# A change to a kernel

A Trainium2 kernel in Tile. Each change is traced through the code before it is run; then its result is given, and at the end why.

## The inputs

From the reference program:

~~~python
D_MODEL = 2048
BATCH = 1
SEQ = 256
DEPTH = 1
PLE_DIM = 256
BLK = 128
EPS = 1e-6
A_HEAD_DIM = 128
A_WIDTH = D_MODEL // 2
A_HEADS = A_WIDTH // A_HEAD_DIM
A_BRANCHES = ((128, 1), (512, 4), (2048, 16))
B_HEAD_DIM = 64
B_WIDTH = D_MODEL - A_WIDTH
B_HEADS = B_WIDTH // B_HEAD_DIM
B_GROUP = 8
B_KV_HEADS = B_HEADS // B_GROUP
B_WINDOW = 128
MIX_WIDTH = A_WIDTH + B_WIDTH
IN_COLS = 3 * A_WIDTH + B_WIDTH + 2 * B_KV_HEADS * B_HEAD_DIM
N_GROUPS = 4
EXPERTS_PER_GROUP = 8
N_EXPERTS = N_GROUPS * EXPERTS_PER_GROUP
TOP_K = 2
D_EXPERT = D_MODEL // 8
kernel_name = "hymba_dilated_sinkswa_hiermoe_ple"
_drawn_inputs = setup_inputs
def setup_inputs(seed: int = 0) -> dict:
    key = jax.random.key(seed)
    ks = jax.random.split(key, 20)
    def nrm(k, shape, scale):
        return jax.random.normal(k, shape, jnp.float32) * scale
    return {
        "x": nrm(ks[0], (BATCH, SEQ, D_MODEL), 1.0),
        "p": nrm(ks[1], (DEPTH, BATCH, SEQ, PLE_DIM), 1.0),
        "w_in": nrm(ks[2], (DEPTH, D_MODEL, IN_COLS), D_MODEL ** -0.5),
        "w_out": nrm(ks[3], (DEPTH, MIX_WIDTH, D_MODEL), MIX_WIDTH ** -0.5),
        "sinks": nrm(ks[4], (DEPTH, B_HEADS), 1.0),
        "g_mix": 1.0 + nrm(ks[5], (DEPTH, D_MODEL), 0.02),
        "g_moe": 1.0 + nrm(ks[6], (DEPTH, D_MODEL), 0.02),
        "g_ple": 1.0 + nrm(ks[7], (DEPTH, D_MODEL), 0.02),
        "g_final": 1.0 + nrm(ks[8], (D_MODEL,), 0.02),
        "w_grp": nrm(ks[9], (DEPTH, D_MODEL, N_GROUPS), D_MODEL ** -0.5),
        "b_grp": nrm(ks[10], (DEPTH, N_GROUPS), 0.01),
        "w_exp": nrm(ks[11], (DEPTH, D_MODEL, N_GROUPS, EXPERTS_PER_GROUP), D_MODEL ** -0.5),
        "b_exp": nrm(ks[12], (DEPTH, N_GROUPS, EXPERTS_PER_GROUP), 0.01),
        "w_gate": nrm(ks[13], (DEPTH, N_EXPERTS, D_MODEL, D_EXPERT), D_MODEL ** -0.5),
        "w_up": nrm(ks[14], (DEPTH, N_EXPERTS, D_MODEL, D_EXPERT), D_MODEL ** -0.5),
        "w_down": nrm(ks[15], (DEPTH, N_EXPERTS, D_EXPERT, D_MODEL), D_EXPERT ** -0.5),
        "w_ple": nrm(ks[16], (DEPTH, PLE_DIM, D_MODEL), PLE_DIM ** -0.5),
        "w_ple_gate": nrm(ks[17], (DEPTH, D_MODEL, D_MODEL), D_MODEL ** -0.5),
    }
def setup_inputs(seed=0):
    import zlib
    import numpy as np
    out = dict(_drawn_inputs(seed))
    spreads = {}
    factors = {'g_ple': 39.959, 'g_final': 8.194, 'b_grp': 5.384, 'b_exp': 4.703}
    for name, (base, spread) in spreads.items():
        noise = np.random.default_rng([zlib.crc32(name.encode()), seed]).standard_normal(out[name].shape)
        drawn = base * np.exp(spread * noise) if base else spread * noise
        out[name] = __import__('jax').numpy.asarray(drawn.astype(out[name].dtype))
    for name, factor in factors.items():
        out[name] = (out[name] * factor).astype(out[name].dtype)
    return out
~~~

## The kernel

This version passes the check below. Parts that the changes do not touch are left out, as marked.

~~~python
import math
import numpy as np
import concourse.bass as bass
import concourse.tile as tile
from concourse import bacc, bass_utils, mybir
from concourse._compat import with_exitstack
from concourse.masks import make_identity
F32 = mybir.dt.float32
F32R = mybir.dt.float32r
BF16 = mybir.dt.bfloat16
I32 = mybir.dt.int32
U32 = mybir.dt.uint32
AF = mybir.ActivationFunctionType
ALU = mybir.AluOpType
AX = mybir.AxisListType
PSUM = bass.MemoryType.PSUM
P = 128
S = 256
D = 2048
NT = 2
NC = D // P
IN_COLS = 4352
AH = 8
BH = 16
BP = BH // 2
NG = 4
EPG = 8
NE = NG * EPG
GW = 8
NL = GW + NE
DE = 256
CAP = 32
PLE = 256
EPS = 1e-6
BIG = 1.0e30
RUSH = ((0, 0, 0, 0, 0), (20, 20, 40, 20, 20))
CUT = (2, 4, 7, 8)
LAST = (1, 1)
UNITS = (((0, 1), (2, 3), (4, 5), (6, 7)), ((2, 3), (6, 7), (0, 1), (4, 5)))
W4 = 1
ON_V = (0, 1, 2, 3, 4)
CUT_G = (0, 4, 5, 6)
LOOK = 2
HURRY = 40
SECOND = (0, 1)
BLOCKS = ((0, 512), (512, 512), (1024, 512), (1536, 256), (1792, 256))
CHUNK = [b // P for b, _ in BLOCKS]
WARM = (1, 1)
START = (6, 8)
PACE = ((0,) + (2,) * 7, (0,) + (2,) * 7, (2, 4, 4, 4), (4, 3, 1, 0))
QA, KA, VA, QB, KB = 0, 1024, 2048, 3072, 4096
class Ring:
    def __init__(self, nc):
        self.nc, self.slots, self.turn = nc, [], 0
    def grow(self, pool, n):
        self.slots += [[self.turn + 0.5, pool] for _ in range(n)]
    def tile(self, shape, name, dtype=F32, keep=False):
        self.turn += 1
        slot = min(self.slots, key=lambda s: s[0])
        slot[0] = math.inf if keep else self.turn
        self.last = slot
        return slot[1].tile(shape, dtype, name=name, tag="w")
    def load(self, view, shape, name, keep=False):
        w = self.tile(shape, name, keep=keep)
        self.nc.sync.dma_start(w, view)
        return w
    def free(self, slots):
        for slot in slots:
            slot[0] = self.turn + 0.5
@with_exitstack
def layer(ctx, tc, T, out):
    nc = tc.nc
    V, A, G, PE = nc.vector, nc.scalar, nc.gpsimd, nc.tensor
# ... lines 74 to 76 left out
    const = ctx.enter_context(tc.tile_pool(name="const", bufs=1))
    ident = const.tile([P, P], F32, name="ident")
    ones = const.tile([P, P], F32, name="ones")
    eps = const.tile([P, 1], F32, name="eps")
    iota0 = const.tile([P, NE], F32, name="iota0")
    iota1 = const.tile([P, NE], F32, name="iota1")
    ones_b = const.tile([P, P], BF16, name="ones_b")
    triu_b = const.tile([P, P], BF16, name="triu_b")
    gmoe = const.tile([P, NC], F32, name="gmoe")
    gmoe_r = const.tile([P, NC], F32, name="gmoe_r")
    wcomb = const.tile([P, NT, NE], F32, name="wcomb")
    rank = const.tile([P, NT, NE], F32, name="rank")
    rstd1 = const.tile([P, NT], F32, name="rstd1")
    cnt_i = const.tile([P, 1], I32, name="cnt_i")
    sel = const.tile([P, P], F32, name="sel")
    brt = const.tile([P, NL], F32, name="brt")
    ss4 = const.tile([P, NT, 4], F32, name="ss4")
    hpool = ctx.enter_context(tc.tile_pool(name="hpool", bufs=1))
    h = hpool.tile([P, NT, D], F32, name="h")
    h_flat = h.rearrange("p t d -> p (t d)")
    ring1 = ctx.enter_context(tc.tile_pool(name="ring1", bufs=6))
# ... lines 98 to 100 left out
    mixed.grow(ctx.enter_context(tc.tile_pool(name="mixed", bufs=4, reuse_waits="tile")), 4)
    mix_hi, mix_lo = zip(*[[mixed.tile([P, NC // 2, S], "mixed", F32R) for _ in range(2)] for _ in range(2)][::-1])
    pool_mix = tc.tile_pool(name="mix", bufs=1, reuse_waits="tile")
    mix = pool_mix.__enter__()
    gmix = mix.tile([P, NC], F32, name="gmix")
    sink = mix.tile([P, BH], F32, name="sink")
    nsink = mix.tile([P, BH], F32, name="nsink")
    wr = mix.tile([P, NC * NL + 96 - NL], F32, name="wr")
    wr_v = wr[:, 0 : NC * NL].rearrange("p (b c n) -> p b c n", b=4, c=4)
    def rows4(v):
        return v.rearrange("(b p c) -> p b c", b=4, c=4)
# ... lines 112 to 115 left out
    first = [ring.tile([P, 4, 512], "w") for _ in range(4)]
    def load_x(b):
        cs = slice(b * 512, (b + 1) * 512)
        for t in range(NT):
            nc.sync.dma_start(h[:, t, cs], x[t * P : (t + 1) * P, cs])
    for b in range(4):
        load_x(b)
        nc.sync.dma_start(first[b], w_in_v[:, b, :, QB : QB + 512])
    G.dma_start(sink, T["sinks"].to_broadcast([P, BH]))
    G.dma_start(gmoe, T["g_moe"][0].rearrange("(p c) -> p c", c=NC))
    G.dma_start(gmoe_r.rearrange("p (b c) -> p b c", b=4), rows4(T["g_moe"][0]))
    G.dma_start(brt[:, 0:NG], T["b_grp"].to_broadcast([P, NG]))
    G.dma_start(brt[:, GW:NL], T["b_exp"].rearrange("o g e -> o (g e)").to_broadcast([P, NE]))
    V.memset(eps, EPS)
    V.memset(brt[:, NG:GW], -BIG)
    def router_setup():
        G.memset(wr[:, NC * NL :], 0.0)
        G.memset(wr_v[:, :, :, NG:GW], 0.0)
        for b in range(4):
            rows = slice(b * 512, (b + 1) * 512)
            nc.sync.dma_start(wr_v[:, b, :, 0:NG], T["w_grp"][0][rows].rearrange("(p c) g -> p c g", c=4))
            nc.sync.dma_start(wr_v[:, b, :, GW:NL], T["w_exp"][0][rows].rearrange("(p c) g e -> p c (g e)", c=4))
        triu = qkv.tile([P, P], F32, name="triu", tag="bias", bufs=4)
        G.memset(triu, 1.0)
        G.affine_select(triu, triu, [[1, P]], ALU.is_ge, 0.0, base=0, channel_multiplier=-1)
        G.iota(iota0, [[1, NE]], base=0, channel_multiplier=0, allow_small_or_imprecise_dtypes=True)
        G.iota(iota1, [[1, NE]], base=1, channel_multiplier=0, allow_small_or_imprecise_dtypes=True)
# ... lines 143 to 147 left out
        wv = wr_v.rearrange("p b c n -> p (b c) n")
        V.tensor_tensor(wv, wv, gmoe_r.unsqueeze(2).to_broadcast([P, NC, NL]), ALU.mult)
    pool_split = tc.tile_pool(name="split", bufs=4, reuse_waits="tile")
    split = pool_split.__enter__()
    pool_qkv = tc.tile_pool(name="qkv", bufs=1, reuse_waits="tile")
    qkv = pool_qkv.__enter__()
    pool_xn = tc.tile_pool(name="xn", bufs=1, side="right", reuse_waits="tile")
    xn = pool_xn.__enter__()
    xn_hi = xn.tile([P, NC, S], F32R, name="xn_hi")
    xn_lo = xn.tile([P, NC, S], F32R, name="xn_lo")
    pool_mm = tc.tile_pool(name="ps_mm", bufs=2, space=PSUM, reuse_waits="tile")
    ps_mm = pool_mm.__enter__()
    pool_at = tc.tile_pool(name="ps_at", bufs=1, space=PSUM, reuse_waits="tile")
    ps_at = pool_at.__enter__()
    dist = qkv.tile([P, 2 * P], F32, name="dist")
    nlc_a = qkv.tile([P, 2 * P], F32, name="nlc_a")
    nlc_b = qkv.tile([P, 2 * P], F32, name="nlc_b")
    def distance_tables():
        di = qkv.tile([P, 2 * P], I32, name="di", tag="bias", bufs=4)
        m4 = qkv.tile([P, 2 * P], I32, name="m4", tag="bias", bufs=4)
        cc = qkv.tile([P, 2 * P], F32, name="cc", tag="bias", bufs=4)
        tmp = qkv.tile([P, 2 * P], F32, name="tmp", tag="bias", bufs=4)
# ... lines 170 to 185 left out
    ssq = mix.tile([P, NT, 4], F32, name="ssq")
    rstd0 = mix.tile([P, NT], F32, name="rstd0")
    rb = qkv.tile([P, S], F32, name="rb")
    def x_block(b):
        h_v = h[:, :, b * 512 : (b + 1) * 512].rearrange("p t (q c) -> p t c q", c=4)
        for c in range(0, 4, 2):
            tp = ps_at.tile([P, 2, S], F32, name="tp", tag="S", bufs=2)
# ... lines 193 to 195 left out
            for k in range(2):
                n = 4 * b + c + k
                A.activation(xn_hi[:, n, :], tp[:, k, :], AF.Copy, scale=gmix[:, n : n + 1])
            for k in range(2):
                n = 4 * b + c + k
                V.scalar_tensor_tensor(
                    xn_lo[:, n, :], tp[:, k, :], gmix[:, n : n + 1], xn_hi[:, n, :].bitcast(F32), ALU.mult, ALU.subtract
                )
    def x_squares(b):
        for t in range(NT):
            jk = qkv.tile([P, 512], F32, name="jk", tag="tt", bufs=2)
            hb = h[:, t, b * 512 : (b + 1) * 512]
            if t:
                V.tensor_tensor_reduce(jk, hb, hb, 1.0, 0.0, ALU.mult, ALU.add, ssq[:, t, b : b + 1])
            else:
                A.activation(jk, hb, AF.Square, accum_out=ssq[:, t, b : b + 1])
    def input_factor():
        V.tensor_reduce(rstd0, ssq, AX.X, ALU.add)
        A.activation(rstd0, rstd0, AF.Sqrt, bias=eps, scale=1.0 / D)
        V.reciprocal(rstd0, rstd0)
    def input_factor_rows():
        tp = ps_at.tile([P, 2, S], F32, name="tp", tag="S", bufs=2)
        for t in range(NT):
            rc = qkv.tile([P, P], F32, name="rc", tag="bias", bufs=4)
            V.tensor_scalar(rc, ones, rstd0[:, t : t + 1], None, ALU.mult)
            PE.matmul(tp[:, 0, t * P : (t + 1) * P], rc, ident, start=(t == 0), stop=True, skip_group_check=True)
        V.tensor_copy(rb, tp[:, 0, :])
    def split_w(wv, n):
        wh = split.tile([P, 512], F32R, name="wh", tag="wh")
        wl = split.tile([P, 512], F32R, name="wl", tag="wl")
        with tc.high_priority(HURRY):
            A.activation(wh[:, :n], wv, AF.Copy)
            V.tensor_tensor(wl[:, :n], wv, wh[:, :n].bitcast(F32), ALU.subtract)
        return wh, wl
    def chunk(ps, c, whl, n, token_major):
        wh, wl = whl
        if token_major:
            for t in range(NT):
                o = ps[:, t * n : (t + 1) * n]
                xh = xn_hi[:, c, t * P : (t + 1) * P]
                xl = xn_lo[:, c, t * P : (t + 1) * P]
                PE.matmul(o, xh, wh[:, :n], start=(c == 0), stop=False, skip_group_check=True)
                PE.matmul(o, xh, wl[:, :n], start=False, stop=False, skip_group_check=True)
                PE.matmul(o, xl, wh[:, :n], start=False, stop=(c == NC - 1), skip_group_check=True)
        else:
            for f in range(n // P):
                o = ps[:, f * S : (f + 1) * S]
                fh = wh[:, f * P : (f + 1) * P]
                fl = wl[:, f * P : (f + 1) * P]
                PE.matmul(o, fh, xn_hi[:, c, :], start=(c == 0 and f % 2 == 0), stop=False, skip_group_check=True)
                PE.matmul(o, fh, xn_lo[:, c, :], start=False, stop=False, skip_group_check=True)
                PE.matmul(o, fl, xn_hi[:, c, :], start=False, stop=(c == NC - 1), skip_group_check=True)
    def load_columns(col, n, b0, nb):
        w = ring.tile([P, nb, 4, n], "w")
        for b in range(nb):
            nc.sync.dma_start(w[:, b], w_in_v[:, b0 + b, :, col : col + n])
        return w
    def projection(col, n, token_major, ws=(), ahead=()):
        ps = ps_mm.tile([P, 1024], F32, name="ps", tag="mm")
        nb = 512 // n
        ws = list(ws)
        ahead = list(ahead)
        for b0 in range(0, 4, nb):
            w = ws.pop(0) if ws else load_columns(col, n, b0, nb)
            for k in range(4 * nb):
                whl = ahead.pop(0) if ahead else split_w(w[:, k // 4, k % 4, :], n)
                chunk(ps, 4 * b0 + k, whl, n, token_major)
        return ps
    def scaled(dst, ps, scale):
        n = dst.shape[1]
        V.scalar_tensor_tensor(
            dst, ps, scale, rb.unsqueeze(1).to_broadcast([P, n, S]), ALU.mult, ALU.mult
        )
    kpad = qkv.tile([P, 2, 2, S], F32, name="kpad")
    vb = qkv.tile([P, NT, P], F32, name="vb")
    qb = qkv.tile([P, BP, S], F32, name="qb")
    with tc.manual_schedule():
        ps = ps_mm.tile([P, 1024], F32, name="ps", tag="mm")
        def cut(n):
            return split_w(first[n // 4][:, n % 4, :], 512)
        idle = ps_at.tile([P, 512], F32, name="idle", tag="O")
        for _ in range(START[0]):
            PE.matmul(idle[:, 0:P], ones, ones, start=True, stop=True)
        x_block(0)
        kv_w = [load_columns(KB, 256, b, 2) for b in (0, 2)]
        for _ in range(START[1]):
            PE.matmul(idle[:, 0:P], ones, ones, start=True, stop=True)
        ahead = [cut(n) for n in range(3)]
        for n in range(NC):
            chunk(ps, n, ahead.pop(0), 512, False)
            if n + 3 < NC:
                ahead.append(cut(n + 3))
            else:
                ahead.append(split_w(kv_w[0][:, 0, n + 3 - NC, :], 256))
            if n in (0, 4, 8):
                x_block(n // 4 + 1)
            if n in (5, 7, 9, 11):
                x_squares((n - 5) // 2)
            if n == 11:
                input_factor()
        input_factor_rows()
    scaled(qb[:, 0:4, :], ps.rearrange("p (f s) -> p f s", f=4), -(64.0 ** -0.5))
    G.memset(kpad, 0.0)
    ps = projection(KB, 256, False, kv_w, ahead)
    for g in range(2):
        for i in range(2):
            V.tensor_tensor(kpad[i * 64 : (i + 1) * 64, g, i, :], ps[g * 64 : (g + 1) * 64, 0:S], rb[i * 64 : (i + 1) * 64, :], ALU.mult)
    vbt = qkv.tile([P, S], F32, name="vbt")
    V.tensor_tensor(vbt, ps[:, S : 2 * S], rb, ALU.mult)
    tp = ps_at.tile([P, 2, S], F32, name="tp", tag="S", bufs=2)
    for t in range(NT):
        PE.transpose(tp[:, 0, t * P : (t + 1) * P], vbt[:, t * P : (t + 1) * P], ident)
    A.copy(vb.rearrange("p t d -> p (t d)"), tp[:, 0, :])
    V.tensor_scalar(nsink, sink, -1.0, None, ALU.mult)
    distance_tables()
    def head_bias(slope, nlc):
        nb = qkv.tile([P, 2 * P], F32, name="nb", tag="bias", bufs=4)
        G.tensor_scalar(nb, dist, slope, None, ALU.mult)
        G.tensor_tensor(nb, nb, nlc, ALU.add)
        return nb
    def normalise(pr, den, n):
        rec = qkv.tile([P, 4], F32, name="rec", tag="rec", bufs=3)
        V.reciprocal(rec[:, : 2 * n], den[:, : 2 * n])
        for i in range(n):
            V.tensor_scalar(pr[:, i, 0:P], pr[:, i, 0:P], rec[:, 2 * i : 2 * i + 1], None, ALU.mult)
            V.tensor_scalar(pr[:, i, P:384], pr[:, i, P:384], rec[:, 2 * i + 1 : 2 * i + 2], None, ALU.mult)
    def masked_exp(tt, pr, i, s0, s1, nb, first, nm, den):
        V.tensor_tensor_reduce(tt[:, i, 0:P], s0, nb[:, P : 2 * P], 1.0, first, ALU.add, ALU.min, nm[:, 2 * i : 2 * i + 1])
        V.tensor_tensor_reduce(tt[:, i, P:384], s1, nb, 1.0, first, ALU.add, ALU.min, nm[:, 2 * i + 1 : 2 * i + 2])
        A.activation(pr[:, i, 0:P], tt[:, i, 0:P], AF.Exp, bias=nm[:, 2 * i : 2 * i + 1], scale=-1.0, accum_out=den[:, 2 * i : 2 * i + 1])
        A.activation(pr[:, i, P:384], tt[:, i, P:384], AF.Exp, bias=nm[:, 2 * i + 1 : 2 * i + 2], scale=-1.0, accum_out=den[:, 2 * i + 1 : 2 * i + 2])
    def probs_t(pr, i):
        tp = ps_at.tile([P, 512], F32, name="tpp", tag="T")
        for b in range(3):
            PE.transpose(tp[:, b * P : (b + 1) * P], pr[:, i, b * P : (b + 1) * P], ident)
        pt = qkv.tile([P, 384], F32, name="pt", tag="pt", bufs=3)
        A.copy(pt, tp[:, 0:384])
        return pt
    def put_mixed(kc, o):
        hi, lo = mix_hi[kc // 8][:, kc % 8, :], mix_lo[kc // 8][:, kc % 8, :]
        A.activation(hi, o, AF.Copy)
        V.tensor_tensor(lo, o, hi.bitcast(F32), ALU.subtract)
    def head_a(hd, q, k, v, i):
        s = ps_at.tile([P, 512], F32, name="s", tag="S", bufs=2)
        PE.matmul(s[:, 0:P], q[:, i, 0:P], k[:, i, 0:P], start=True, stop=True, skip_group_check=True)
        PE.matmul(s[:, P:384], q[:, i, P:S], k[:, i, :], start=False, stop=True, skip_group_check=True)
        nb = head_bias(2.0 ** (-8.0 * (hd + 1) / AH), nlc_a)
        tt = qkv.tile([P, 2, 384], F32, name="tt", tag="tt", bufs=2)
        nm = qkv.tile([P, 4], F32, name="nm", tag="nm", bufs=3)
        den = qkv.tile([P, 4], F32, name="den", tag="den", bufs=3)
        masked_exp(tt, tt, 0, s[:, 0:P], s[:, P:384], nb, 3.0e38, nm, den)
        normalise(tt, den, 1)
        pt = probs_t(tt, 0)
        o = ps_at.tile([P, 512], F32, name="o", tag="O")
        PE.matmul(o[:, 0:S], v[:, 0, i * P : (i + 1) * P], pt[:, 0:S], start=True, stop=False, skip_group_check=True)
        PE.matmul(o[:, P:S], v[:, 1, i * P : (i + 1) * P], pt[:, S:384], start=False, stop=True, skip_group_check=True)
        put_mixed(hd, o[:, 0:S])
    def pair_b(j):
        kv = j // 4
        s0 = ps_at.tile([P, 512], F32, name="s0", tag="S", bufs=2)
        s1 = ps_at.tile([P, 512], F32, name="s1", tag="S", bufs=2)
        PE.matmul(s0[:, 0:S].rearrange("p (i k) -> p i k", i=2), qb[:, j, 0:P], kpad[:, kv, :, 0:P], start=True, stop=True)
        PE.matmul(s1, qb[:, j, P:S], kpad[:, kv].rearrange("p i k -> p (i k)"), start=True, stop=True)
        tt = qkv.tile([P, 2, 384], F32, name="tt", tag="tt", bufs=2)
        nm = qkv.tile([P, 4], F32, name="nm", tag="nm", bufs=3)
        den = qkv.tile([P, 4], F32, name="den", tag="den", bufs=3)
        es = qkv.tile([P, 4], F32, name="es", tag="es", bufs=3)
        for i in range(2):
            hd = 2 * j + i
            nb = head_bias(2.0 ** (-8.0 * (hd + 1) / BH), nlc_b)
            masked_exp(tt, tt, i, s0[:, i * P : (i + 1) * P], s1[:, i * S : (i + 1) * S], nb, nsink[:, hd : hd + 1], nm, den)
        V.tensor_tensor(
            es.rearrange("p (i t) -> p i t", i=2), nm.rearrange("p (i t) -> p i t", i=2),
            sink[:, 2 * j : 2 * j + 2].unsqueeze(2).to_broadcast([P, 2, 2]), ALU.add,
        )
        A.activation(es, es, AF.Exp)
        V.tensor_tensor(den, den, es, ALU.add)
        normalise(tt, den, 2)
        o = ps_at.tile([P, 512], F32, name="o", tag="O")
        pts = [probs_t(tt, i) for i in range(2)]
        for i in range(2):
            PE.matmul(o[i * 64 : (i + 1) * 64, 0:S], vb[:, 0, kv * 64 : (kv + 1) * 64], pts[i][:, 0:S], start=True, stop=False, skip_group_check=True)
        for i in range(2):
            PE.matmul(o[i * 64 : (i + 1) * 64, P:S], vb[:, 1, kv * 64 : (kv + 1) * 64], pts[i][:, S:384], start=False, stop=True, skip_group_check=True)
        put_mixed(AH + j, o[:, 0:S])
    def proj_fm(col, dst, scale):
        scaled(dst, projection(col, 512, False).rearrange("p (f s) -> p f s", f=4), scale)
    proj_fm(QB + 512, qb[:, 4:8, :], -(64.0 ** -0.5))
    for half in range(2):
        qa = qkv.tile([P, 4, S], F32, name="qa", tag="qa", bufs=2)
        ka = qkv.tile([P, 4, S], F32, name="ka", tag="ka", bufs=2)
        va = qkv.tile([P, NT, 512], F32, name="va", tag="va", bufs=1)
        pairs = iter(range(BP) if half == 0 else ())
        for _, j in zip(range(3), pairs):
            pair_b(j)
        proj_fm(QA + 512 * half, qa, -(128.0 ** -0.5))
        for _, j in zip(range(3), pairs):
            pair_b(j)
        proj_fm(KA + 512 * half, ka, 1.0)
        for j in pairs:
            pair_b(j)
        ps = projection(VA + 512 * half, 512, True)
        for t in range(NT):
            A.activation(va[:, t, :], ps[:, t * 512 : (t + 1) * 512], AF.Copy, scale=rstd0[:, t : t + 1])
        for i in range(4):
            head_a(4 * half + i, qa, ka, va, i)
        if half == 0:
            with tc.manual_schedule():
                router_setup()
    pool_xn.__exit__(None, None, None)
    ring.grow(ctx.enter_context(tc.tile_pool(name="ring2", bufs=4, side="right", reuse_waits="tile")), 4)
    pool_qkv.__exit__(None, None, None)
    ring.grow(ctx.enter_context(tc.tile_pool(name="ring3", bufs=6, side="right", reuse_waits="tile")), 6)
    lg = ps_at.tile([P, 512], F32, name="lg", tag="O")
    work = tc.tile_pool(name="work", bufs=1, reuse_waits="tile")
# ... lines 411 to 413 left out
    def out_part(cb, k0):
        if k0 == 8:
            outs[cb] = ps_mm.tile([P, 1024], F32, name="ps", tag="mm")
        ps = outs[cb]
        for k1 in (k0, k0 + 4):
            w = ring.load(w_out_v[:, k1 : k1 + 4, cb * 512 : (cb + 1) * 512], [P, 4, 512], "w")
            for k in range(4):
                kc = k1 + k
                wh, wl = split_w(w[:, k, :], 512)
                for t in range(NT):
                    o = ps[:, t * 512 : (t + 1) * 512]
                    mh, ml = (m[kc // 8][:, kc % 8, t * P : (t + 1) * P] for m in (mix_hi, mix_lo))
                    PE.matmul(o, mh, wh, start=(kc == 8), stop=False, skip_group_check=True)
                    PE.matmul(o, mh, wl, start=False, stop=False, skip_group_check=True)
                    PE.matmul(o, ml, wh, start=False, stop=(kc == 7), skip_group_check=True)
    def out_rows(cb):
        ps = outs[cb]
        for t in range(NT):
# ... lines 432 to 434 left out
            tp = ps_at.tile([P, 4, P], F32, name="tp", tag="S", bufs=2)
            for c in range(4):
                PE.transpose(tp[:, c, :], hb_v[:, c, :], ident)
            jk = ps_at.tile([P, 512], F32, name="jk", tag="T")
# ... lines 439 to 442 left out
            ht = wk.tile([P, 4, P], F32, name="ht", tag="ht", bufs=3)
# ... lines 444 to 467 left out
    ha = ctx.enter_context(tc.tile_pool(name="hacc", bufs=1, reuse_waits="tile"))
    hid_all = ha.tile([P, NE, 2, CAP], F32, name="hid_all")
    acc = [ha.tile([P, NT, 512], F32, name="acc0")]
    pool_exs = tc.tile_pool(name="exs", bufs=1, reuse_waits="tile")
    exs = pool_exs.__enter__()
    pool_ex = tc.tile_pool(name="ex", bufs=1, reuse_waits="tile")
    exq = pool_ex.__enter__()
    ss = const.tile([P, NT], F32, name="ss")
    V.tensor_reduce(ss, ss4, AX.X, ALU.add)
    A.activation(rstd1, ss, AF.Sqrt, bias=eps, scale=1.0 / D)
    V.reciprocal(rstd1, rstd1)
    spare = hid_all[:, 8:16].rearrange("p e c r -> p (e c r)")
    L = spare[:, 0 : NT * NL].rearrange("p (t n) -> p t n", t=NT)
# ... lines 481 to 484 left out
    gix = const.tile([P, NT, 8], U32, name="gix")
    eix = const.tile([P, NT, 8], U32, name="eix")
    ohg = const.tile([P, NT, NG], F32, name="ohg")
    M = const.tile([P, NT, NE], BF16, name="M")
# ... lines 489 to 493 left out
    psk = ctx.enter_context(tc.tile_pool(name="ps_ks", bufs=1, space=PSUM, reuse_waits="tile"))
    pool_pe = tc.tile_pool(name="ps_ex", bufs=2, space=PSUM, reuse_waits="tile")
    pse = pool_pe.__enter__()
    def busy(v, n):
        idle = psk.tile([P, 512], F32, name="idle", tag="tp")
        for _ in range(n):
            PE.matmul(idle[0:32, :], v, h[:, 0, 0:512], start=True, stop=True)
# ... lines 501 to 505 left out
    V.tensor_tensor(
        ohg, iota0[:, 0:NG].unsqueeze(1).to_broadcast([P, NT, NG]), gix[:, :, 0:1].to_broadcast([P, NT, NG]), ALU.not_equal
    )
    V.scalar_tensor_tensor(
        le.rearrange("p t (g e) -> p t g e", g=NG), ohg.unsqueeze(3).to_broadcast([P, NT, NG, EPG]), -BIG,
        L[:, :, GW:NL].rearrange("p t (g e) -> p t g e", g=NG), ALU.mult, ALU.add,
    )
# ... lines 513 to 517 left out
    V.tensor_tensor(
        eq, iota0.unsqueeze(1).unsqueeze(1).to_broadcast([P, NT, 2, NE]),
        eix[:, :, 0:2].unsqueeze(3).to_broadcast([P, NT, 2, NE]), ALU.is_equal,
    )
    V.tensor_tensor(M, eq[:, :, 0, :], eq[:, :, 1, :], ALU.add)
    cu = psk.tile([P, 512], F32, name="cu", tag="dn")
    PE.matmul(cu[:, 0 : 2 * NE], triu_b, M.rearrange("p t e -> p (t e)"), start=True, stop=False, skip_group_check=True)
    PE.matmul(cu[:, NE : 2 * NE], ones_b, M[:, 0, :], start=False, stop=True, skip_group_check=True)
    V.tensor_tensor(rank, cu[:, 0 : 2 * NE].rearrange("p (t e) -> p t e", t=NT), M, ALU.mult)
    pg = const.tile([P, NT], F32, name="pg")
    ngm = const.tile([P, NT], F32, name="ngm")
    w1 = const.tile([P, NT], F32, name="w1")
    w2 = const.tile([P, NT], F32, name="w2")
    ex = const.tile([P, NT], F32, name="ex")
    cmax = const.tile([P, 1], F32, name="cmax")
    def weights():
        V.tensor_scalar(ngm, gmax[:, :, 0], -1.0, None, ALU.mult)
        for t in both:
            A.activation(ohg[:, t, :], L[:, t, 0:NG], AF.Exp, bias=ngm[:, t : t + 1], accum_out=pg[:, t : t + 1])
        V.reciprocal(pg, pg)
        V.tensor_tensor(ex, emax[:, :, 1], emax[:, :, 0], ALU.subtract)
        A.activation(ex, ex, AF.Exp)
        V.tensor_scalar(w1, ex, 1.0, None, ALU.add)
# ... lines 541 to 543 left out
        for t in both:
            V.tensor_scalar(wcomb[:, t, :], eq[:, t, 1, :], w2[:, t : t + 1], None, ALU.mult)
            V.scalar_tensor_tensor(wcomb[:, t, :], eq[:, t, 0, :], w1[:, t : t + 1], wcomb[:, t, :], ALU.mult, ALU.add)
        PE.matmul(cu[:, 2 * NE : 3 * NE], ones_b, M[:, 0, :], start=False, stop=False, skip_group_check=True)
        PE.matmul(cu[:, 2 * NE : 3 * NE], ones_b, M[:, 1, :], start=False, stop=True, skip_group_check=True)
        V.tensor_reduce(cmax, cu[:, 2 * NE : 3 * NE], AX.X, ALU.max)
        V.tensor_copy(cnt_i, cmax)
# ... lines 551 to 554 left out
    h_v = h.rearrange("p t (q c) -> p t c q", c=NC)
    io4 = iota1.unsqueeze(1).to_broadcast([P, 4, CAP])
    n_groups = NE // 4
    def spread(v, t, g):
        return v[:, t, 4 * g : 4 * g + 4].unsqueeze(2).to_broadcast([P, 4, CAP])
    def take(steps, n):
        for _ in zip(range(n), steps):
            pass
    def gather(g, xg):
        gr = exq.tile([P, NT, P], F32, name="gr", tag="gr")
        for t in range(NT):
            V.tensor_tensor(gr[:, t, :].rearrange("p (e r) -> p e r", e=4), spread(rank, t, g), io4, ALU.is_equal)
            V.tensor_scalar(gr[:, t, :], gr[:, t, :], rstd1[:, t : t + 1], None, ALU.mult)
        for c in range(0, NC, 4):
            px = pse.tile([P, 4, P], F32, name="px", tag="px")
            for k in range(4):
                for t in range(NT):
                    PE.matmul(px[:, k, :], h_v[:, t, c + k, :], gr[:, t, :], start=(k == 0 and t == 0), stop=(t == 1), skip_group_check=True)
            V.tensor_tensor(xg[:, c : c + 4, :], px, gmoe[:, c : c + 4].unsqueeze(2).to_broadcast([P, 4, P]), ALU.mult)
            yield
    def gather_first(xg):
        gr = exs.tile([P, NT, CAP], F32, name="gr0", tag="pw")
        rows = acc[0][:, 1, :]
        ps = pse.tile([P, 512], F32, name="px0", tag="px")
        tp = pse.tile([P, 4, P], F32, name="px1", tag="px")
        for t in range(NT):
            V.tensor_scalar(gr[:, t, :], iota1, rank[:, t, 0:1], rstd1[:, t : t + 1], ALU.is_equal, ALU.mult)
        for t in range(NT):
            for b in range(4):
# ... lines 584 to 586 left out
                )
        ps_v, rows_v = (v.rearrange("p (q c) -> p c q", c=4) for v in (ps, rows))
        A.copy(rows_v[:, 0:2, :], ps_v[:, 0:2, :])
        V.tensor_copy(rows_v[:, 2:4, :], ps_v[:, 2:4, :])
        for c in range(4):
            PE.transpose(tp[:, c, :], rows_v[:, c, :], ident)
            if c % 2:
                cs = slice(c - 1, c + 1)
                gv = gmoe_r.rearrange("p (b c) -> p c b", b=4)[:, cs, :]
                V.tensor_tensor(
                    xg[:, cs], tp[:, cs].rearrange("p c (b r) -> p c b r", b=4),
                    gv.unsqueeze(3).to_broadcast([P, 2, 4, CAP]), ALU.mult,
                )
    def load_expert(e):
        ws = []
        for name, v in (("wg", w_gate[e]), ("wu", w_up[e])):
            parts = []
            for i in range(2):
                w = ring.tile([P, NC // 2, DE], name)
                if e:
                    nc.sync.dma_start(w, v.rearrange("(p c) f -> p c f", c=NC)[:, 8 * i : 8 * i + 8, :])
                else:
                    nc.sync.dma_start(
                        w.rearrange("p (b c) f -> p b c f", b=2), v.rearrange("(b p c) f -> p b c f", b=4, c=4)[:, 2 * i : 2 * i + 2]
                    )
                parts.append(w)
            ws.append(parts)
        return ws
    def hidden(e, xg):
        q = e % 4
        ws = load_expert(e)
        gu = pse.tile([P, 2, DE], F32, name="gu", tag="gu")
        gs = exq.tile([P, 2, DE], F32, name="gs", tag="gs")
        gt = psk.tile([P, 4, P], F32, name="gt", tag="tp")
        for k, i in [(k, i) for k in range(2) for i in range(4)]:
# ... lines 622 to 627 left out
            if i == 3:
                if k:
                    V.tensor_copy(gs[:, k, :], gu[:, k, :])
                else:
                    A.copy(gs[:, k, :], gu[:, k, :])
            yield
        for k in range(2):
            for c in range(2):
                PE.matmul(
                    gt[:, 2 * k + c, :], gs[:, k, :].rearrange("p (q c) -> p c q", c=2)[:, c, :], sel,
                    start=(k == 0 and c == 0), stop=True, skip_group_check=True,
                )
# ... lines 640 to 642 left out
    def load_down(g, b):
        v = w_down[4 * g : 4 * g + 4].rearrange("e (p c) d -> c p e d", c=2)
        return [ring.load(v[c, :, :, 512 * b : 512 * b + 512], [P, 4, 512], "wd") for c in range(2)]
    def place_weights(g, gw):
        for t in range(NT):
            gv = gw[:, t, :].rearrange("p (e r) -> p e r", e=4)
            V.tensor_tensor(gv, spread(rank, t, g), io4, ALU.is_equal)
            V.tensor_tensor(gv, gv, spread(wcomb, t, g), ALU.mult)
        return gw
    def places(g, pw):
        gw = place_weights(g, exs.tile([P, NT, P], F32, name="gw", tag="gw"))
        tp = psk.tile([P, 512], F32, name="tpw", tag="tp")
        for t in range(NT):
            PE.transpose(tp[:, t * P : (t + 1) * P], gw[:, t, :], ident)
        A.copy(pw, tp[:, 0:S])
    def products(dn, g, wd):
        for c in range(2):
            for q in range(4):
                PE.matmul(
                    dn[32 * q : 32 * q + 32, :], hid_all[:, 4 * g + q, c, :], wd[c][:, q, :],
                    start=(c == 0), stop=(c == 1),
                )
    def down(g, wd, y):
        dn = psk.tile([P, 512], F32, name="dn", tag="dn")
        products(dn, g, wd)
        A.copy(y, dn)
    def spread_rows(g, b, y, pw):
        for t in range(NT):
            sc = psk.tile([P, 512], F32, name="sc", tag="sc", bufs=2)
            PE.matmul(sc, pw[:, t * P : (t + 1) * P], y, start=True, stop=True)
            a = acc[b][:, t, :]
            V.tensor_tensor(a, h[:, t, 0:512] if g == 0 and b == 0 else a, sc, ALU.add)
    def overflow():
# ... lines 676 to 678 left out
        for t in range(NT):
            mt = exq.tile([P, NC, P], F32, name="mt", tag="xg")
            for c in range(NC):
                px = pse.tile([P, P], F32, name="pxm", tag="px")
                sc = exs.tile([P, P], F32, name="scm", tag="gw")
# ... lines 684 to 686 left out
            with tc.For_i(0, NE, 1) as i:
                we = w1[:, 0:1]
                V.tensor_copy(we, wov[:, t, bass.ds(i, 1)])
                gu = pse.tile([P, 2, DE], F32, name="guf", tag="gu")
                for c in range(0, NC, 2):
                    for k, src in enumerate((w_gate, w_up)):
                        w = exs.tile([P, 2, DE], F32, name="wf", tag="y")
# ... lines 694 to 696 left out
                hf = exq.tile([P, DE], F32, name="hf", tag="gr")
# ... lines 698 to 700 left out
                tp = psk.tile([P, 512], F32, name="tpf", tag="tp")
                for c in range(2):
                    PE.transpose(tp[:, c * P : (c + 1) * P], hf.rearrange("p (q c) -> p c q", c=2)[:, c, :], ident)
                hft = exs.tile([P, 2, P], F32, name="hft", tag="gw")
                V.tensor_copy(hft.rearrange("p c t -> p (c t)"), tp[:, 0:S])
                for j in range(8):
                    wd = exs.tile([P, 2, DE], F32, name="wdf", tag="y")
                    nc.sync.dma_start(wd, w_down[bass.ds(i, 1)].rearrange("o (p c) d -> p (o c) d", c=2)[:, :, DE * j : DE * j + DE])
                    sc = psk.tile([P, 512], F32, name="scf", tag="sc", bufs=2)
# ... lines 710 to 713 left out
    def embedding():
# ... lines 715 to 719 left out
        for c in range(2):
            wple.append(ring.load(v[:, c, :], [P, D], "wple", keep=True))
            slots.append(ring.last)
        pin_v = pin.rearrange("p t (q c) -> p t c q", c=2)
        px = psk.tile([P, 2, S], F32, name="pxp", tag="sc", bufs=2)
# ... lines 725 to 728 left out
        for n in range(8):
            t, j = n % 2, n // 2
            sc = psk.tile([P, 512], F32, name="scp", tag="sc", bufs=2)
# ... lines 732 to 737 left out
    def load_gain():
        for (base, n), first in zip(BLOCKS, CHUNK):
            c = n // P
            G.dma_start(gple[:, first : first + c], T["g_ple"][0][base : base + n].rearrange("(p c) -> p c", c=c))
    for g in range(n_groups):
        if g == n_groups - 1:
            rest = [ring.tile([P, 2, NT, 512], "acc", keep=True) for _ in range(2)]
# ... lines 745 to 750 left out
        xg = exq.tile([P, NC, P], F32, name="xg", tag="xg")
# ... lines 752 to 757 left out
        if g == 2:
            gfin, extra = (ring.tile([P, D], "late", keep=True) for _ in range(2))
            emb = [ring.tile([P, NT, 1024], "emb", keep=True) for _ in range(2)]
# ... lines 761 to 770 left out
        pw = exs.tile([P, S], F32, name="pw", tag="pw")
        places(g, pw)
        y = exs.tile([P, 512], F32, name="y", tag="y")
# ... lines 774 to 778 left out
    fin = ctx.enter_context(tc.tile_pool(name="fin", bufs=1, reuse_waits="tile"))
    split = ctx.enter_context(tc.tile_pool(name="split2", bufs=3, reuse_waits="tile"))
    psf = ctx.enter_context(tc.tile_pool(name="ps_fin", bufs=2, space=PSUM, reuse_waits="tile"))
    n_hi, n_lo = ([ring.tile([P, NC // 2, S], name, F32R, True) for _ in range(2)] for name in ("n_hi", "n_lo"))
    z = h
    ss4 = fin.tile([P, NT, 4], F32, name="ss4f")
    ss5 = fin.tile([P, NT, len(BLOCKS)], F32, name="ss5")
    rstd2 = fin.tile([P, NT], F32, name="rstd2")
    def block(b):
        base, n = BLOCKS[b]
        return acc[base // 512][:, :, base % 512 : base % 512 + n]
    def operand(b):
        chunks = BLOCKS[b][1] // P
        a_v = block(b).rearrange("p t (q c) -> p t c q", c=chunks)
        for c in range(0, chunks, 2):
            tp = psk.tile([P, 2, S], F32, name="tpn", tag=("tp", "sc")[c // 2], bufs=1 + c // 2)
# ... lines 795 to 797 left out
            for k in range(2):
                n = CHUNK[b] + c + k
                A.activation(n_hi[n // 8][:, n % 8, :], tp[:, k, :], AF.Copy, scale=gple[:, n : n + 1])
            for k in range(2):
                n = CHUNK[b] + c + k
                V.scalar_tensor_tensor(
                    n_lo[n // 8][:, n % 8, :], tp[:, k, :], gple[:, n : n + 1], n_hi[n // 8][:, n % 8, :].bitcast(F32), ALU.mult, ALU.subtract
                )
            yield
    def squares(b):
        for t in range(NT):
            jk = split.tile([P, 512], F32, name="jk", tag="wl")
            A.activation(jk[:, : BLOCKS[b][1]], block(b)[:, t, :], AF.Square, accum_out=ss5[:, t, b : b + 1])
    def load_gate(b, part):
        base, n = BLOCKS[b]
        chunks = n // P
        width = D // chunks
        rows = T["w_ple_gate"][0][base : base + n].rearrange("(q c) n -> q c n", c=chunks)
        return ring.load(rows[:, :, part * width : (part + 1) * width], [P, chunks, width], "wpg", True), ring.last
    def gate_part(o, t, n, whl, start, stop):
        nh = n_hi[n // 8][:, n % 8, t * P : (t + 1) * P]
        nl = n_lo[n // 8][:, n % 8, t * P : (t + 1) * P]
        PE.matmul(o, nh, whl[0], start=start, stop=False, skip_group_check=True)
        PE.matmul(o, nh, whl[1], start=False, stop=False, skip_group_check=True)
        PE.matmul(o, nl, whl[0], start=False, stop=stop, skip_group_check=True)
    def cols(cb):
        return slice(cb * 512, (cb + 1) * 512)
    def cuts():
        for b in range(len(BLOCKS) - 1):
            chunks = BLOCKS[b][1] // P
            for part in range(chunks):
                w, slot = load_gate(b, part if b < len(BLOCKS) - 2 else 1 - part)
                for n in range(4):
                    i, k = n // chunks, n % chunks
                    whl = split_w(w[:, k, 512 * i : 512 * i + 512], 512)
                    if n == 3:
                        ring.free([slot])
                    yield whl
    def last_cuts(ws):
        w_hi, w_lo = ([ring.tile([P, 4, 512], name, F32R, True) for _ in range(2)] for name in ("w_hi", "w_lo"))
        for n in range(8):
            wv = ws[n // 4][:, n % 2, 512 * (n // 2 % 2) : 512 * (n // 2 % 2) + 512]
            hi, lo = w_hi[n // 4][:, n % 4, :], w_lo[n // 4][:, n % 4, :]
            A.activation(hi, wv, AF.Copy)
            (G if n in CUT_G else V).tensor_tensor(lo, wv, hi.bitcast(F32), ALU.subtract)
            yield hi, lo
    class Ahead:
        def __init__(self, pieces, n):
            self.pieces, self.n, self.ready = pieces, n, []
        def look(self, n):
            while len(self.ready) < n:
                p = next(self.pieces, None)
                if p is None:
                    break
                self.ready.append(p)
        def next(self):
            self.look(self.n + 1)
            return self.ready.pop(0)
    def gate(pieces):
        for b in range(len(BLOCKS) - 1):
            chunks = BLOCKS[b][1] // P
            for cb in range(4) if b < len(BLOCKS) - 2 else (2, 3, 0, 1):
                ps = psf.tile([P, 1024], F32, name="ps", tag="mm")
                for k in range(chunks):
# ... lines 862 to 876 left out
                    yield
    def factor(dst, ss):
        V.tensor_reduce(dst, ss, AX.X, ALU.add)
        V.tensor_scalar(dst, dst, 1.0 / D, EPS, ALU.mult, ALU.add)
        G.tensor_tensor(dst, dst, mhalf, ALU.pow)
    def finish(t, cb, ps):
        i = 4 * t + cb
# ... lines 884 to 886 left out
        E = V if i in ON_V else G
        with tc.high_priority(RUSH[t][0]):
            A.activation(sg, ps, AF.Sigmoid, scale=rstd2[:, t : t + 1])
        with tc.high_priority(RUSH[t][1]):
            E.tensor_tensor(sg, sg, eb, ALU.mult)
# ... lines 892 to 895 left out
    def norm_rows(t):
        r = fin.tile([P, 1], F32, name="r", tag="r", bufs=2)
        with tc.high_priority(RUSH[t][4]):
            factor(r, ss4[:, t, :])
        for cb in range(4):
            finish_rows(t, cb, r)
    def finish_rows(t, cb, r):
        o = z[:, t, cols(cb)]
        V.scalar_tensor_tensor(o, acc[cb][:, t, :], r, gfin[:, cols(cb)], ALU.mult, ALU.mult)
        nc.sync.dma_start(out[t * P : (t + 1) * P, cols(cb)], o)
    def last_operand(t, tp):
        a_v = block(4)[:, t, :].rearrange("p (q c) -> p c q", c=2)
        for k in range(2):
            PE.transpose(tp[:, t, k, :], a_v[:, k, :], ident)
        ts = slice(t * P, (t + 1) * P)
        for k in range(2):
            n = CHUNK[4] + k
            A.activation(n_hi[n // 8][:, n % 8, ts], tp[:, t, k, :], AF.Copy, scale=gple[:, n : n + 1])
        for k in range(2):
            n = CHUNK[4] + k
            V.scalar_tensor_tensor(
                n_lo[n // 8][:, n % 8, ts], tp[:, t, k, :], gple[:, n : n + 1], n_hi[n // 8][:, n % 8, ts].bitcast(F32), ALU.mult, ALU.subtract
            )
        jk = split.tile([P, 512], F32, name="jk", tag="wl")
        A.activation(jk[:, : BLOCKS[4][1]], block(4)[:, t, :], AF.Square, accum_out=ss5[:, t, 4:5])
        factor(rstd2[:, t : t + 1], ss5[:, t, :])
    def bank(t, cb, tag):
        ps = psk.tile([P, 512], F32, name="ps", tag=tag, bufs=2 if tag == "sc" else 1)
        PE.matmul(ps, n_hi[0][0:1, 0, 0:P], n_hi[0][0:1, 0:2, :].rearrange("p c t -> p (c t)"), start=True, stop=True)
        A.copy(ps, z[:, t, cols(cb)])
        return ps
    nc.sync.dma_start(extra[0:1, :], T["g_final"].unsqueeze(0))
    for j in range(4):
        tp = psk.tile([P, 512], F32, name="tpg", tag="sc", bufs=2)
# ... lines 930 to 938 left out
    y_all = extra[:, 1024:1536]
    def whole(gs, b):
        return b == len(BLOCKS) - 1 and gs[0] in pw_all
    y_hi = fin.tile([P, 512], F32R, name="y_hi")
    y_lo = fin.tile([P, 512], F32R, name="y_lo")
    def weigh(g):
        gw = place_weights(g, extra[:, 1536:1792].rearrange("p (t q) -> p t q", t=NT))
        yield
        tp = psk.tile([P, 512], F32, name="tpw", tag="sc", bufs=2)
        for t in range(NT):
            PE.transpose(tp[:, t * P : (t + 1) * P], gw[:, t, :], ident)
        V.tensor_reduce(wrow[:, g : g + 1], tp[:, 0:S], AX.X, ALU.add)
        V.tensor_scalar(held[g], tp[:, 0:S], 0.0, None, ALU.is_gt)
        if g in pw_all:
            A.copy(pw_all[g], tp[:, 0:S])
        yield
    def load_rows(gs, b):
        base, n = BLOCKS[b]
        v = w_down[4 * gs[0] : 4 * gs[-1] + 4].rearrange("e (p c) d -> c p e d", c=2)
        return [ring.load(v[c, :, :, base : base + n], [P, 4 * len(gs), n], "wd") for c in range(2)]
    def down_rows(gs, b, wd, tag):
        n = BLOCKS[b][1]
        dn = psk.tile([P, 512], F32, name="dn", tag=tag)
        parts = [slice(n * j, n * j + n) for j in range(len(gs))]
        for j, g in enumerate(gs):
            products(dn[:, parts[j]], g, [w[:, 4 * j : 4 * j + 4, :] for w in wd])
        if whole(gs, b):
            A.copy(y_all[:, : n * len(gs)], dn[:, : n * len(gs)])
            return
        for part, g in zip(parts, gs):
            w = wrow[:, g : g + 1]
            A.activation(y_hi[:, part], dn[:, part], AF.Copy, scale=w)
            V.scalar_tensor_tensor(y_lo[:, part], dn[:, part], w, y_hi[:, part].bitcast(F32), ALU.mult, ALU.subtract)
    def last_rows_in(gs, b, wd):
        n = BLOCKS[b][1]
        dn = [psk.tile([P, 512], F32, name="dn", tag=tag, bufs=k) for tag, k in (("tp", 1), ("sc", 2))]
        sc = psk.tile([P, 512], F32, name="sc", tag="sc", bufs=2)
        for j, g in enumerate(gs):
            products(dn[j][:, 0:n], g, [w[:, 4 * j : 4 * j + 4, :] for w in wd])
            A.copy(y_all[:, n * j : n * j + n], dn[j][:, 0:n])
        for j, g in enumerate(gs):
            for t in range(NT):
                PE.matmul(
# ... lines 982 to 987 left out
    def add_rows(gs, b):
        n = BLOCKS[b][1]
        ab = block(b)
        for t in range(0, NT, 512 // n):
            sc = psk.tile([P, 512], F32, name="sc", tag="sc", bufs=2)
            ts = range(t, t + 512 // n)
            for i, u in enumerate(ts):
                o = sc[:, n * i : n * i + n]
                terms = [
                    (rows, y, n * j)
                    for j, g in enumerate(gs)
                    for rows, y in (((pw_all[g], y_all),) if whole(gs, b) else ((held[g], y_hi), (held[g], y_lo)))
# ... lines 1000 to 1047 left out
    tp = psk.tile([P, NT, 2, P], F32, name="tpn", tag="tp")
# ... lines 1049 to 1065 left out
NAMES = (
# ... lines 1067 to 1069 left out
def kernel(**inputs):
    arrays = {f"in_{n}_dram": np.ascontiguousarray(inputs[n]) for n in NAMES}
    nc = bacc.Bacc("TRN2", target_bir_lowering=False, num_devices=1)
    T = {
        n: nc.dram_tensor(f"in_{n}_dram", arrays[f"in_{n}_dram"].shape, F32, kind="ExternalInput").ap()
        for n in NAMES
    }
    out = nc.dram_tensor("out_0_dram", (1, S, D), F32, kind="ExternalOutput").ap()
    with tile.TileContext(nc) as tc:
        layer(tc, T, out[0])
    r = bass_utils.run_bass_kernel_spmd(nc, [arrays], core_ids=[0])
    return r.results[0]["out_0_dram"]
~~~

## The check

Each version is built for the chip and then run in the instruction-level simulator with its race detector on. The run must end, and the outputs must be finite and agree with the reference within bounds. A version can fail by a data race, a semaphore race, a deadlock, NaN or inf, wrong values, a read of memory that it has not written, or a refusal by the build. The simulator fills memory that was never written with NaN and refuses most reads of bytes that still belong to an earlier tile. Tile gives a tile its slot at its first write; tiles of one tag take their slots in the order in which the code first writes them, while other ready work may be reordered; a deadlock over slots is found when the kernel is built. The race detector takes semaphore waits and drains, with what follows from them, as order. Queue order serves between TensorE's matmuls and transposes, except in the row-tile case below; on another engine it does not order a compute instruction's write after an earlier compute instruction's read, whatever the distance. It also counts as data races, when nothing orders them, two engines on one PSUM bank and 32-partition quadrant, reads included; two matmuls from different row tiles of one tiling mode into one bank and quadrant; and two Pool instructions in which different Q7 cores both read or both write the same 16 partitions, the cores being counted from each operand's start partition. A wait on an engine's compute instruction covers its earlier compute instructions. Most reads of SBUF or PSUM bytes last written under another tensor's name are refused, padding included.

## Change 1, to the kernel above

~~~diff
--- before.py
+++ after.py
@@ -261,14 +261,28 @@
                 whl = ahead.pop(0) if ahead else split_w(w[:, k // 4, k % 4, :], n)
                 chunk(ps, 4 * b0 + k, whl, n, token_major)
         return ps
-    def scaled(dst, ps, scale):
-        n = dst.shape[1]
+    def scaled(dst, ps, scale, first=0):
+        n, m = dst.shape[1:]
         V.scalar_tensor_tensor(
-            dst, ps, scale, rb.unsqueeze(1).to_broadcast([P, n, S]), ALU.mult, ALU.mult
+            dst, ps, scale, rb[:, first : first + m].unsqueeze(1).to_broadcast([P, n, m]), ALU.mult, ALU.mult
         )
-    kpad = qkv.tile([P, 2, 2, S], F32, name="kpad")
+    kpad = qkv.tile([P, 2, 2, P], F32, name="kpad")
+    k_hi = qkv.tile([P, 2, S], F32R, name="k_hi")
+    k_lo = qkv.tile([P, 2, 2, S], F32R, name="k_lo")
     vb = qkv.tile([P, NT, P], F32, name="vb")
-    qb = qkv.tile([P, BP, S], F32, name="qb")
+    qb = qkv.tile([P, BP, P], F32, name="qb")
+    qs = []
+    def queries_b(half, ps):
+        ps_v = ps.rearrange("p (f s) -> p f s", f=4)
+        scaled(qb[:, 4 * half : 4 * half + 4, :], ps_v[:, :, 0:P], -(64.0 ** -0.5), 0)
+        qt = qkv.tile([P, 4, P], F32, name="qt", tag="tt", bufs=2)
+        scaled(qt, ps_v[:, :, P:S], -(64.0 ** -0.5), P)
+        q = qkv.tile([P, 4, 2, P], F32R, name="qs", tag=("qa", "ka")[half], bufs=2)
+        for i in range(2):
+            own, other = slice(64 * i, 64 * i + 64), slice(64 - 64 * i, 128 - 64 * i)
+            A.activation(q[own, :, i, :], qt[own], AF.Copy)
+            V.tensor_tensor(q[other, :, i, :], qt[own], q[own, :, i, :].bitcast(F32), ALU.subtract)
+        qs.append(q)
     with tc.manual_schedule():
         ps = ps_mm.tile([P, 1024], F32, name="ps", tag="mm")
         def cut(n):
@@ -294,12 +308,21 @@
             if n == 11:
                 input_factor()
         input_factor_rows()
-    scaled(qb[:, 0:4, :], ps.rearrange("p (f s) -> p f s", f=4), -(64.0 ** -0.5))
+    queries_b(0, ps)
     G.memset(kpad, 0.0)
+    G.memset(k_lo, 0.0)
     ps = projection(KB, 256, False, kv_w, ahead)
+    kf = qkv.tile([P, S], F32, name="kf", tag="bias", bufs=4)
+    V.tensor_tensor(kf, ps[:, 0:S], rb, ALU.mult)
     for g in range(2):
+        gs = slice(64 * g, 64 * g + 64)
         for i in range(2):
-            V.tensor_tensor(kpad[i * 64 : (i + 1) * 64, g, i, :], ps[g * 64 : (g + 1) * 64, 0:S], rb[i * 64 : (i + 1) * 64, :], ALU.mult)
+            rows = slice(64 * i, 64 * i + 64)
+            A.activation(k_hi[rows, g, :], kf[gs], AF.Copy)
+            V.tensor_copy(kpad[rows, g, i, :], kf[gs, 0:P])
+        for i in range(2):
+            rows = slice(64 * i, 64 * i + 64)
+            V.tensor_tensor(k_lo[rows, g, i, :], kf[gs], k_hi[gs, g, :].bitcast(F32), ALU.subtract)
     vbt = qkv.tile([P, S], F32, name="vbt")
     V.tensor_tensor(vbt, ps[:, S : 2 * S], rb, ALU.mult)
     tp = ps_at.tile([P, 2, S], F32, name="tp", tag="S", bufs=2)
@@ -354,8 +377,11 @@
         kv = j // 4
         s0 = ps_at.tile([P, 512], F32, name="s0", tag="S", bufs=2)
         s1 = ps_at.tile([P, 512], F32, name="s1", tag="S", bufs=2)
-        PE.matmul(s0[:, 0:S].rearrange("p (i k) -> p i k", i=2), qb[:, j, 0:P], kpad[:, kv, :, 0:P], start=True, stop=True)
-        PE.matmul(s1, qb[:, j, P:S], kpad[:, kv].rearrange("p i k -> p (i k)"), start=True, stop=True)
+        PE.matmul(s0[:, 0:S], qb[:, j, :], kpad[:, kv].rearrange("p i k -> p (i k)"), start=True, stop=True)
+        for i in range(2):
+            o, q = s1[:, i * S : (i + 1) * S], qs[j // 4][:, j % 4, i, :]
+            PE.matmul(o, q, k_hi[:, kv, :], start=(i == 0), stop=False, skip_group_check=True)
+            PE.matmul(o, q, k_lo[:, kv, i, :], start=False, stop=True, skip_group_check=True)
         tt = qkv.tile([P, 2, 384], F32, name="tt", tag="tt", bufs=2)
         nm = qkv.tile([P, 4], F32, name="nm", tag="nm", bufs=3)
         den = qkv.tile([P, 4], F32, name="den", tag="den", bufs=3)
@@ -380,7 +406,7 @@
         put_mixed(AH + j, o[:, 0:S])
     def proj_fm(col, dst, scale):
         scaled(dst, projection(col, 512, False).rearrange("p (f s) -> p f s", f=4), scale)
-    proj_fm(QB + 512, qb[:, 4:8, :], -(64.0 ** -0.5))
+    queries_b(1, projection(QB + 512, 512, False))
     for half in range(2):
         qa = qkv.tile([P, 4, S], F32, name="qa", tag="qa", bufs=2)
         ka = qkv.tile([P, 4, S], F32, name="ka", tag="ka", bufs=2)
~~~

### Trace

1. The diff, hunk by hunk.
- Hunk 1: `scaled` gains `first`. `kpad` shrinks to [P,2,2,128]. New F32R tiles `k_hi` [P,2,256] and `k_lo` [P,2,2,256]. `qb` shrinks to [P,8,128]. New `queries_b` writes `qb`, `qt` (tag "tt") and `q` (F32R, tag "qa" or "ka", bufs=2).
- Hunk 2: `queries_b(0, ps)`, `G.memset(k_lo, 0.0)`, `kf` (tag "bias"); ScalarE and VectorE fill `k_hi`, `kpad`, `k_lo`.
- Hunk 3: `pair_b` forms `s0` from the new `kpad`, and `s1` by four F32R matmuls in one bank of tag "S".
- Hunk 4: `queries_b(1, projection(QB + 512, 512, False))`.

2. `scaled`. For `proj_fm`, m = 256 and first = 0, so the operand is `rb[:, 0:256]` as before. `qb` takes tokens 0:128 with `rb[:, 0:128]`, and `qt` takes tokens 128:256 with `rb[:, 128:256]`. Both read `ps` on VectorE only, with one PSUM input each.

3. Query split. With i = 0, `own` = 0:64 and `other` = 64:128. With i = 1, `own` = 64:128 and `other` = slice(0, 64). `q[own,:,i]` = hi of head 2j+i, and `q[other,:,i]` = `qt[own]` − hi = lo. All 128 partitions of both i slots are written before `pair_b`. Does the subtraction have SBUF inputs in different quadrants? `qt[own]` and `q[own]` both start at 64·i. Only the output moves by 64 partitions.

4. Key split. `kf` rows 0:64 are kv head 0 and rows 64:128 are kv head 1, scaled by `rb`.
- g = 0: `k_hi[0:64,0]` and `k_hi[64:128,0]` both receive hi(`kf[0:64]`).
- g = 1: both halves of `k_hi[:,1]` receive hi(`kf[64:128]`).
- `kpad[rows,g,i]` = `kf[gs, 0:P]`, with zeros elsewhere from the memset. This equals the old `kpad[:, kv, :, 0:P]`.
- `k_lo[rows,g,i]` = `kf[gs]` − `k_hi[gs,g]`. Both inputs start at 64·g, and `k_hi[gs,g]` is written in the loop above. The other 64 rows keep the memset zero.

5. Value of `s1`, head i. The first matmul contracts 128 rows: qhi·khi on `own` plus qlo·khi on `other`. The second gives qhi·klo on `own` (`rows` of `k_lo` equals `own`) plus qlo·0. The sum lacks only lo·lo, the same three terms as `chunk`. The old layout put head i at columns i·256 of `s1`, and the new `o` is the same slice. Index check: j = 0 gives `qs[0][:,0]`, kv 0. j = 3 gives `qs[0][:,3]`, kv 0. j = 4 gives `qs[1][:,0]`, kv 1. j = 7 gives `qs[1][:,3]`, kv 1, matching `qb[:, 4:8]`.

6. Written-bits of `s1`, one bank of 512 fp32. The Trainium skill, "PSUM — Partial Sum Buffer", states that a starting matmul clears the bits of the whole bank on the quadrants written, and that a later one overwrites where the bit is clear.
- i = 0: start clears the bank and writes 0:256; the second matmul adds.
- i = 1: `start=False` finds 256:512 clear and overwrites; the fourth matmul adds.
No second start follows. All four use 128 rows, so there is one row tile. `s0[:, 0:S]` is one started matmul of 256 columns, read as two slices of 128.

7. Tag "qa", two slots. The first writes go `qs[0]` (slot A), `qa` half 0 (slot B), `qa` half 1. The third needs A, freed after the last read of `qs[0]` in `pair_b(3)`. `pair_b(0..2)` precede `proj_fm(QA)`, `pair_b(3..5)` precede `proj_fm(KA)`, and 6 and 7 follow. All are in half 0 and depend on nothing from half 1. Tag "ka" runs `qs[1]`, `ka` half 0, `ka` half 1, and the last waits for `pair_b(7)`. Before the change half 1 had a free slot, so it now waits longer.

Could an early half-1 projection block the pairs? It holds "mm" slots while `scaled` waits. In PSUM the pairs use only `ps_at` tags, and all half-0 projections take their "mm" tiles first, in code order. No cycle forms. The size of `q` is 4·2·128·4 = 4096 B, equal to `qa` at 4·256·4 = 4096 B.

8. Tag "tt", two slots of 3072 B; `qt` needs 2048 B. The order is four `jk`, `qt` (half 0), `qt` (half 1), then the `tt` tiles. Each `qt` is released after its four readers, whose output `q` is the first tile of its tag and finds a slot free. Both `queries_b` calls precede `pair_b(0)`.

9. Tag "bias", four slots of 1024 B; `kf` is 256·4 = 1024 B. The order is `rc`, `rc`, `kf`, then `di`, `cc`, `m4`, `tmp`. If all four tables are live together, the last waits for `kf`. The readers of `kf` write `k_hi`, `kpad` and `k_lo`, which own their slots, so `kf` is released without the tables. The body of `distance_tables` is left out.

10. Space in `qkv`, per partition.
- `kpad`: 4096 → 2048 (−2048).
- `qb`: 8192 → 4096 (−4096).
- `k_hi`: +2048.
- `k_lo`: +4096.
The net is 0 B. PSUM tags are unchanged.

11. Neighbours on GpSimd. `G.memset(kpad, 0.0)` and `G.memset(k_lo, 0.0)` are adjacent. Both start at partition 0 and span 128, so core k writes partitions 16k to 16k+15 in each, and no two cores share a group. The later VectorE writes into both tiles are write-after-write across engines on tracked tiles, which Tile orders with semaphores. `kf` and `vbt` both read `ps` on VectorE, and the new ScalarE copies read SBUF only, so ScalarE and VectorE do not meet on a bank of this `ps`.

12. Legality of new operands.
- `G.memset(k_lo, 0.0)` is the first printed memset on an F32R tile. The earlier F32R writers are ScalarE activations and `tensor_tensor` forms. Whether a GpSimd memset may have a float32r output, the Trainium skill does not say. No printed line settles it, and it stays an open risk of refusal at build.
- `A.activation(k_hi[rows,g,:], kf[gs])` shifts 64 partitions when i ≠ g. The operands take their partitions from dim 0 with starts 0 or 64 and one shared count of 64, which fits the encoding in the Trainium skill, "SBUF — State Buffer".
- The F32R matmuls have both operands F32R, a 128×128 stationary operand and 256 columns, the shapes of `chunk`.
- Tag "qa" now mixes F32R and F32 tiles of equal element size, each written under its own name before any read of the same bytes.

13. Weighing. Indices, values, written-bits, slots and space all close on printed lines, and no fault is certain. The possible fault met first is a refusal of the F32R memset or of the shifted ScalarE copy. The riskiest new access is the read of `k_lo[:, kv, i, :]` over all 128 partitions, closed by `G.memset(k_lo, 0.0)`. Next is the unstarted write to `s1[:, 256:512]`, closed by `start=(i == 0)`. The forecast is a pass, with build refusal as the main alternative.

Verdict before the run: it passes the check (chance of passing: 62 in 100).

### Result

The version was refused by the build.

~~~text
AssertionError: memset: ap has dtype dt.float32r, which MEMSET cannot write (the compiler back end fails NEFF generation with NCC_IXCG864, an ISA check); memset a float32 bitcast of the access pattern instead, ap.bitcast(dt.float32), which fills it with the constant's float32 bits (a float32r matmul truncates the low 12 mantissa bits of whatever the tile holds)
  line 1105, in kernel: layer(tc, T, out[0])
  line 313, in layer: G.memset(k_lo, 0.0)
~~~

## Trying a fix

Step 12 of the trace named this fault as its open risk: `k_lo` is declared F32R, and `G.memset(k_lo, 0.0)`, line 313 of the message, asks MEMSET for a dt.float32r output, which it cannot write. The memset has to go through a float32 view; `kpad` is F32 already.

~~~diff
--- before.py
+++ after.py
@@ -311,5 +311,5 @@
     queries_b(0, ps)
     G.memset(kpad, 0.0)
-    G.memset(k_lo, 0.0)
+    G.memset(k_lo.bitcast(F32), 0.0)
     ps = projection(KB, 256, False, kv_w, ahead)
     kf = qkv.tile([P, S], F32, name="kf", tag="bias", bufs=4)
~~~

The view `k_lo.bitcast(F32)` fills the same bytes with 0.0, whose low mantissa bits are zero, so the float32r matmuls read exact zeros. The write stays under the name of `k_lo`, and slots and space are unchanged. The remaining risk is a fault behind the refusal: the 64-partition shift of the ScalarE copies, or a rule that operands of a float32r matmul must be written as float32r. The other counts closed in the trace, so a pass is likelier. Chance of passing: 77 in 100.

The patched version passed the check.

The run confirms that the build accepts a memset of `k_lo` through a float32 view and that the whole change then passes; the patched version was not run on a chip. The patch cures the fault for the check: the refused instruction becomes a legal one with the same intended zeros. It adds no order and gives up no part of the change. The two remaining risks in the forecast did not show as faults.

## Why change 1 failed

The rule that decides the case comes from the message: MEMSET cannot write a float32r access pattern, and an access pattern carries the dtype of its tile unless it is bitcast. The memsets printed in the kernel before the change (`kpad`, `wr`, `triu`, `eps`, `brt`) all write F32 tiles, which is what protected them. The zeros still matter after the repair, because the 64 rows of each `k_lo[:, kv, i, :]` that VectorE does not write must add nothing to `s1`.

On a chip. The build refuses this version, so no program exists and nothing reaches a chip.

The trace in hindsight. Step 12 reached the line and left it open: "No printed line settles it, and it stays an open risk of refusal at build." Step 13 named the refusal as the main alternative, yet counted the same line as protection ("closed by `G.memset(k_lo, 0.0)`") and forecast a pass. That forecast assumed that an unverified instruction form would build.

The printed code gave a warning. Every other printed memset writes an F32 tile. The tiles whose F32R declaration is printed are, on the printed lines, otherwise written only by `activation`, `tensor_tensor`, `tensor_scalar` and `scalar_tensor_tensor`, and outside matmuls they are read through `.bitcast(F32)`. The new memset was a non-matmul access with neither form, at an early point of the build, so it should have outranked a pass.

Step 13 claims too much when it says that the slots close on printed lines: step 9 leaves the body of `distance_tables` unread. Step 8 miscounts: `x_squares` is called four times and takes one `jk` for each of the `NT` = 2 values of `t`, so eight `jk` tiles precede `qt`, not four. Neither slip has a bearing on the refusal. The second suspicion, the shifted ScalarE copy into `k_hi`, stands unchanged in the patched version and built.

To carry over. When a change adds a memset, check the dtype of the tile it fills: the build refuses MEMSET on a float32r access pattern, and accepts the same fill through `.bitcast(F32)`.
